# A change to a kernel

A Trainium2 kernel in raw Bass. Each change is traced through the code before it is run; then its result is given, and at the end why.

## The inputs

From the reference program:

~~~python
D_MODEL = 1024
BATCH = 1
SEQ = 512
DEPTH = 2
GRID_W = 64
CTX_LEN = 256
HEAD_DIM = 64
SCALE = HEAD_DIM ** -0.5
ROPE_HALF = HEAD_DIM // 2
ROPE_FREQS = HEAD_DIM // 4
ROPE_THETA = 10000.0
Q_BLOCK = 128
A_HEADS = 8
A_KV_HEADS = 2
B_HEADS = 8
B_KV_HEADS = 2
WINDOW = 128
C_HEADS = 8
NA_ROWS = 8
NA_COLS = 16
D_HEADS = 8
DECAY_LORA = 64
ICLR_LORA = 64
GATE_LORA = 128
GN_EPS = 64e-5
RMS_EPS = 1e-6
NEG_INF = -1e30
FFN_HIDDEN = -(-8 * D_MODEL // (3 * 256)) * 256
A_Q = A_HEADS * HEAD_DIM
A_KV = A_KV_HEADS * HEAD_DIM
B_Q = B_HEADS * HEAD_DIM
B_KV = B_KV_HEADS * HEAD_DIM
C_W = C_HEADS * HEAD_DIM
D_W = D_HEADS * HEAD_DIM
EVEN_WIDTHS = (A_Q, A_KV, A_KV, B_Q, B_KV, B_KV)
EVEN_IN = A_Q + 2 * A_KV + B_Q + 2 * B_KV
EVEN_MIX = A_Q + B_Q
D_SHIFT_W = 3 * D_W + DECAY_LORA + ICLR_LORA + GATE_LORA
ODD_IN = 3 * C_W + D_SHIFT_W
ODD_MIX = C_W + D_W
N_EVEN = (DEPTH + 1) // 2
N_ODD = DEPTH // 2
_first_inputs = first_inputs
_narrow_inputs = first_inputs
N_MOD = 6
def setup_inputs(seed=0):
    out = dict(first_inputs(seed))
    for name, value in second_inputs(seed + 1).items():
        if name != "x":
            out[name + "_2"] = value
    return out
def setup_inputs(seed=0):
    import zlib
    import numpy as np
    out = dict(_drawn_inputs(seed))
    spreads = {}
    factors = {'rpb_c': 3.354, 'ln_x_b': 2.758, 'norm_g_2': 3.632, 'ssd_conv_b_2': 7.589, 'ssd_d_2': 8.0}
    for name, (base, spread) in spreads.items():
        noise = np.random.default_rng([zlib.crc32(name.encode()), seed]).standard_normal(out[name].shape)
        drawn = base * np.exp(spread * noise) if base else spread * noise
        out[name] = jnp.asarray(drawn.astype(out[name].dtype))
    for name, factor in factors.items():
        out[name] = (out[name] * factor).astype(out[name].dtype)
    return out
~~~

## The kernel

This version passes the check below. Parts that the changes do not touch are left out, as marked.

~~~python
from contextlib import ExitStack, contextmanager
from dataclasses import dataclass
import numpy as np
import concourse.bass as bass
from concourse import mybir
F32 = mybir.dt.float32
F32R = mybir.dt.float32r
ALU = mybir.AluOpType
ACT = mybir.ActivationFunctionType
AX = mybir.AxisListType.X
P = 128
D = 1024
KD = D // P
CTX = 256
LAT = 512
TOK = CTX + LAT
# ... lines 17 to 31 left out
    def sb(name, shape, dt=F32):
        return ctx.enter_context(nc.sbuf_tensor(f"{name}_{nc.next_id()}", shape, dt))
    def ps(name, shape):
        return ctx.enter_context(nc.psum_tensor(f"{name}_{nc.next_id()}", shape, F32))
# ... lines 36 to 39 left out
        self.hi, self.lo = sb(f"{name}_hi", shape, F32R), sb(f"{name}_lo", shape, F32R)
# ... lines 41 to 52 left out
        self.hi, self.lo = hi, lo
# ... lines 54 to 57 left out
def steps_of(eng, n, body):
    for i in range(min(n, 2)):
        body(i, i, True)
    if n // 2 > 1:
        with eng.Fori(1, n // 2) as t:
            for slot in range(2):
                body(2 * t + slot, slot, False)
    if n % 2 and n > 2:
        body(n - 1, 0, False)
# ... lines 67 to 125 left out
        self.lo = 0 if self.both else CTX
# ... lines 127 to 143 left out
def stream(nc, xT, ones, lay, h, hidden, phases, norms, source=None, taps=None, mu=None):
    phases = planned(phases)
    kinds = {p.kind for p in phases}
    lo = lay.lo
    wide = slice(lo, TOK)
    conv, shift = "conv" in kinds, "shift" in kinds
    W = TOK + (8 if conv else 4)
    Z0 = {0: 2, CTX: CTX + 6} if conv else {0: 1, CTX: CTX + 3}
    MARGIN = 4 if conv else 2
# ... lines 153 to 159 left out
    with ExitStack() as ctx:
        sb, ps = memory(nc, ctx)
# ... lines 162 to 165 left out
        square = [sb(f"square{j}", [P, TOK]) for j in range(2)]
# ... lines 167 to 179 left out
        with stage(nc, *names) as (block, *sems):
# ... lines 181 to 192 left out
                def load(p, i, s):
                    for j in range(2):
                        if not (p.g0 == 0 and is_step(i, 0)):
                            sp.wait_ge(S["w_ready"], 2 * i + (2 * p.g0 + j - 1))
                        sp.dma_start(staged[:, 0:p.KT, j * P:(j + 1) * P],
                                     p.w[:, :, bass.ds(i * p.stride + p.cols[j], P)]).then_inc(w_landed[j], 16)
# ... lines 199 to 332 left out
                def step(q, i, s):
                    p, ahead = phases[q], following(q, i)
                    if ahead:
                        split_hi(*ahead, 1 - s)
                    if is_step(i, 0) and p.stats >= 0:
                        root(p)
                    finish(p, i, s)
# ... lines 340 to 342 left out
            def _(dve):
# ... lines 344 to 379 left out
                def scaled(p, s, j, into, sem, amount):
# ... lines 381 to 475 left out
                def step(q, i, s):
                    p, ahead = phases[q], following(q, i)
                    if ahead:
                        split_lo(*ahead, 1 - s)
                    if is_step(i, 0) and p.stats >= 0:
                        inverse(p)
                    finish(p, i, s)
# ... lines 483 to 520 left out
                def step(p, i, s):
                    if p.kind == "residual" and p.feeds >= 0:
                        for j in range(2):
                            accumulate(i, j, p.feeds, is_step(2 * i + j, 0))
                    if USED[p.kind] == "in_used":
                        store(p, i, s)
# ... lines 527 to 532 left out
def load_tokens(nc, xT, ident, parts):
    jobs = [(src, t, c0 + t) for src, c0 in parts for t in range(0, src.shape[0], P)]
    with ExitStack() as ctx:
        sb, ps = memory(nc, ctx)
        rows = [sb(f"rows{i}", [P, D]) for i in range(len(jobs))]
        turned = [ps(f"turned{i}", [P, 4, P]) for i in range(4)]
# ... lines 539 to 563 left out
def columns(nc, ident, jobs):
    jobs = [(dst, vec, w) for dst, vec, *rest in jobs for w in [rest[0] if rest else P]]
    with ExitStack() as ctx:
        sb, ps = memory(nc, ctx)
        rows = [sb(f"rows{i}", [64, P]) for i in range(len(jobs))]
        turned = [ps(f"turned{i}", [P, 64]) for i in range(2)]
# ... lines 570 to 589 left out
def modulation_rows(nc, w, cond, rows):
# ... lines 591 to 593 left out
    with ExitStack() as ctx:
        sb, ps = memory(nc, ctx)
# ... lines 596 to 598 left out
        with stage(nc, *(f"w_ready{s}" for s in range(3)), *(f"stored{s}" for s in range(3)), "row_ready", "row_copied") as (
# ... lines 600 to 608 left out
            def _(sp):
                def load(t, s, first):
                    if not first:
                        sp.wait_ge(row_ready, 3 * t + (s - 2))
                    sp.dma_start(wbuf[s][:], wr[:, :, bass.ds((3 * t + s) * NC, NC)]).then_inc(w_ready[s], 16)
# ... lines 614 to 625 left out
            def _(dve):
                def copy(t, s, first):
                    dve.wait_ge(row_ready, 3 * t + (s + 1))
                    if not first:
                        dve.wait_ge(stored[s], 16 * t)
                    nc.vector.tensor_copy(row[s][:], acc[s][:]).then_inc(row_copied, 1)
# ... lines 632 to 642 left out
        sb, _ = memory(nc, ctx)
# ... lines 644 to 650 left out
def rms_scale(nc, xT, ones, gain):
    with ExitStack() as ctx:
        sb, ps = memory(nc, ctx)
        square = sb("square", [P, KD, LAT])
        rstd, std, eps = sb("rstd", [P, LAT]), sb("std", [P, LAT]), sb("eps", [P, 1])
        total = ps("total", [P, LAT])
# ... lines 657 to 683 left out
def store_tokens(nc, xT, ident, out):
    with ExitStack() as ctx:
        sb, ps = memory(nc, ctx)
        rows = [sb(f"rows{i}", [P, D]) for i in range(LAT // P)]
        turned = [ps(f"turned{i}", [P, 4, P]) for i in range(4)]
# ... lines 689 to 710 left out
def rope(nc, src, dst, row0, tiles, consts, gains=None):
    block_ones, cos, sin = consts
    with ExitStack() as ctx:
        sb, ps = memory(nc, ctx)
        plain = [sb(f"plain{s}", [P, TOK]) for s in range(2)]
        swapped = [sb(f"swapped{s}", [P, TOK]) for s in range(2)]
        square = [sb(f"square{s}", [P, TOK]) for s in range(2)]
        std = [sb(f"std{s}", [P, TOK]) for s in range(2)]
        rstd = [sb(f"rstd{s}", [P, TOK]) for s in range(2)]
        turned = [sb(f"turned{s}", [P, TOK]) for s in range(2)]
        other = [sb(f"other{s}", [P, TOK]) for s in range(2)]
        eps = sb("eps", [P, 1])
        total = [ps(f"total{s}", [P, 1024]) for s in range(2)]
        with stage(nc, "loaded0", "loaded1", "eps_set", "squared", "summed", "std_ready", "rstd_ready", "parts",
# ... lines 725 to 729 left out
            def _(sp):
                def load(i, s, first):
                    if not first:
                        sp.wait_ge(ready, i - 1)
                    sp.dma_start(plain[s][:], src[bass.ds(i * P + row0, P), :]).then_inc(loaded[s], 16)
                    for h in range(4):
                        sp.dma_start(swapped[s][32 * h:32 * h + 32, :],
                                     src[bass.ds(i * P + (row0 + 32 * (h ^ 1)), 32), :]).then_inc(loaded[s], 16)
# ... lines 738 to 808 left out
def attention(nc, ident, heads, qk, q_row, k_row, per_kv, v, v_row, mix, mix_row, queries, scale,
# ... lines 810 to 814 left out
    with ExitStack() as ctx:
        sb, ps = memory(nc, ctx)
# ... lines 817 to 826 left out
        top, ntop, esink, total, den, rden = stats
# ... lines 828 to 840 left out
        with stage(nc, "loaded0", "loaded1", "w_loaded0", "w_loaded1", "mod_copied", "mod_stored0", "mod_stored1", "v_turned", "v_ready", "raw_ready", "masked",
# ... lines 842 to 860 left out
            def _(sp):
                def load(h, s, last):
                    after(sp, raw_ready, (h - 1) * QT)
                    kv = h if per_kv == 1 else h // per_kv
                    sp.dma_start(qT[s][:, q_from:TOK], qk[bass.ds(h * HD + q_row, HD), q_from:TOK]).then_inc(loaded[s], 16)
                    sp.dma_start(kT[s][:], qk[bass.ds(kv * HD + k_row, HD), :]).then_inc(loaded[s], 16)
                    sp.dma_start(vT[s][:], v[bass.ds(kv * HD + v_row, HD), :]).then_inc(loaded[s], 16)
                    if rpb:
                        for r in range(2):
                            sp.dma_start(hankel[s][64 * r:64 * r + 64, :, :],
                                         bass.AP(rpb[0].tensor, h * (15 * 127) + (1 - r) * 127,
                                                 [[1, 64], [127, 14], [1, 64]])).then_inc(loaded[s], 16)
                    if beside:
                        after(sp, mod_copied, h - 1)
                        sp.dma_start(wbuf[s][:], w_mod[:, :, bass.ds(h * MN, MN)]).then_inc(w_loaded[s], 16)
                heads_of(sp, heads, load)
            @block.tensor
            def _(pe):
# ... lines 879 to 920 left out
                def head(h, s, last):
# ... lines 922 to 929 left out
                    for q in range(QT):
                        ahead, behind, turned = (tile_at(h, s, last, q + i) for i in (1, -1, -2))
# ... lines 932 to 950 left out
            def _(dve):
# ... lines 952 to 991 left out
                def head(h, s, last):
# ... lines 993 to 996 left out
                    for q in range(QT):
                        ahead, behind, turned = (tile_at(h, s, last, q + i) for i in (1, -1, -2))
# ... lines 999 to 1064 left out
def even_mixer(nc, ident, proj, rot, mix, consts, gains, window, sinks, beside=(None, None)):
# ... lines 1066 to 1072 left out
CH = 64
NCH = TOK // CH
def rwkv_features(nc, mixed, w2, a2, g2, cols, block_ones, reset, arrays, dec, bonus, gate):
    (kk_c, ka_c, rk_c, w0_c, a0_c) = cols
    with ExitStack() as ctx:
        sb, ps = memory(nc, ctx)
# ... lines 1079 to 1082 left out
        kk, sq, nrm, rr = sb("kk", [P, TOK]), sb("sq", [P, TOK]), sb("nrm", [P, TOK]), sb("rr", [P, TOK])
# ... lines 1084 to 1093 left out
        with stage(nc, "lora_loaded", "lora_ready", "loaded0", "loaded1", "zw_ready", "za_ready", "sig_ready", "kk_squared",
# ... lines 1095 to 1108 left out
            def _(sp):
# ... lines 1110 to 1112 left out
                def load(m, s, first):
                    if not (type(m) is int and m < 2):
                        sp.wait_ge(tail_ready, m - 1)
                        sp.wait_ge(gate_ready, m - 1)
                    for n, t in enumerate((r[s], k[s], v[s])):
                        sp.dma_start(t[:], mixed[bass.ds(m * P + n * RW, P), :]).then_inc(loaded[s], 16)
                    sp.dma_start(ws[s][:], w2.rearrange("d l n -> l d n")[:, :, bass.ds(m * P, P)]).then_inc(loaded[s], 16)
                    sp.dma_start(asl[s][:], a2.rearrange("d l n -> l d n")[:, :, bass.ds(m * P, P)]).then_inc(loaded[s], 16)
                    sp.dma_start(gs[s][:], g2[:, bass.ds(m * P, P)]).then_inc(loaded[s], 16)
# ... lines 1122 to 1246 left out
def rwkv_chunks(nc, ident, masks, arrays, mixed, chunks):
    H = RW // P
    LEV = 5
    with ExitStack() as ctx:
        sb, ps = memory(nc, ctx)
# ... lines 1252 to 1275 left out
        with stage(nc, *names) as (block, *sems):
# ... lines 1277 to 1290 left out
            def _(sp):
                def load(i, s, first):
                    if not first:
                        sp.wait_ge(S["y_c"], 2 * i - 2)
                        sp.wait_ge(S["f_c"], 2 * i - 2)
                    cols = bass.ds(i * CH, CH)
                    for d in range(2):
                        for dst, name in ((ar[s][d][:, :, 0, :], "alpha"), (ar[s][d][:, :, 1, :], "rho"),
                                          (be[s][d][:], "beta"), (ka[s][d][:], "kappa")):
                            sp.dma_start(dst, dv(name, d)[:, :, cols]).then_inc(loaded[s], 16)
                    sp.dma_start(vf[s][:], mixed[2 * RW:3 * RW, :].rearrange("(h k) t -> k h t", k=P)[:, :, cols]
                                 ).then_inc(loaded[s], 16)
# ... lines 1303 to 1481 left out
                def step(i, s, first):
                    fresh = first and s == 0
                    for d in range(2):
                        wait(pool, "lt_ready", i, d)
                        if not fresh:
                            wait_last(pool, "lx_p", i, d, LEV)
                        for n in range(1, LEV + 1):
                            op = nc.gpsimd.tensor_tensor(lev[d][n][:], lt[d][:], wide(masks[:, d, 3 + n, :]), ALU.mult)
                        op.then_inc(S["levels"], 1)
                    for d in range(2):
                        wait(pool, "y_c", i, d)
                        wait(pool, "f_c", i, d)
                        wait(pool, "h_c", i, d)
                        wait(pool, "g_c", i, d)
                        pool.dma_start(chunks[d, bass.ds(i, 1)].rearrange("o p a n -> (o p) a n"),
                                       res[d][:].rearrange("p a h c -> p a (h c)")).then_inc(stored[d], 16)
# ... lines 1498 to 1500 left out
def rwkv_recurrence(nc, chunks, dec, ys):
# ... lines 1502 to 1504 left out
    with ExitStack() as ctx:
        sb, ps = memory(nc, ctx)
# ... lines 1507 to 1513 left out
        with stage(nc, "dec_loaded", "loaded0", "loaded1", "cleared", "grown_p", "y_p", "grown_c", "state_ready", "y_c",
# ... lines 1515 to 1527 left out
            def _(sp):
                for d in range(2):
                    sp.dma_start(wc[d][:], dec[d].rearrange("(h k) n -> k h n", k=P)).then_inc(dec_loaded, 16)
                def load(i, s, latent, first):
                    if not first:
                        sp.wait_ge(y_c, 2 * i - 2)
                        sp.wait_ge(state_ready, 2 * i - 2)
                    for d in range(2):
                        sp.dma_start(res[s][d][:].rearrange("p a h c -> p a (h c)"),
                                     chunks[d, bass.ds(order(i, d, latent), 1)].rearrange("o p a n -> (o p) a n")
                                     ).then_inc(loaded[s], 16)
# ... lines 1539 to 1564 left out
                def step(i, s, latent, first):
                    for d in range(2):
                        dve.wait_ge(grown_p, 2 * i + (d + 1))
                        nc.vector.tensor_tensor(grown[d][:], g_ps[d][:], res[s][d][:, 2], ALU.add).then_inc(grown_c, 1)
                        dve.wait_ge(grown_c, 2 * i + (d + 1))
                        dve.wait_ge(y_p, 2 * i + (d + 1))
                        dve.sem_inc(passed, 1)
                        w = wc[d][:, :, bass.ds(order(i, d, latent), 1)].to_broadcast([P, H, HD])
                        nc.vector.tensor_tensor(state[d][:], grown[d][:], w, ALU.mult).then_inc(state_ready, 1)
                    for d in range(2):
                        if latent and not (type(i) is int and i < CC + 2):
                            dve.wait_ge(stored[s], (i - s) * 16 - 32 * (CC // 2))
                        nc.vector.tensor_tensor(y[s][d][:], y_ps[d][:], res[s][d][:, 3], ALU.add).then_inc(y_c, 1)
# ... lines 1578 to 1589 left out
def rwkv_readout(nc, ys, block_ones, ln_w, ln_b, bonus, gate, mix, row0):
    TILES = RW // P
    with ExitStack() as ctx:
        sb, ps = memory(nc, ctx)
        y = [[sb(f"y{s}{n}", [P, LAT]) for n in range(4)] for s in range(2)]
        total, centred, square, std, out = ([sb(f"{n}{s}", [P, LAT]) for s in range(2)]
# ... lines 1596 to 1599 left out
        with stage(nc, "eps_set", "loaded0", "loaded1", "total_ready", "mean_ready", "square_ready", "centred_ready", "var_ready", "std_ready",
# ... lines 1601 to 1605 left out
            def _(sp):
                def load(i, s, first):
                    if not first:
                        sp.wait_ge(ready, i - 1)
                    for n, src in enumerate((ys[0], ys[1], bonus, gate)):
                        sp.dma_start(y[s][n][:], src[bass.ds(i * P, P), :]).then_inc(loaded[s], 16)
# ... lines 1612 to 1614 left out
                def step(i, s, first):
                    pe.wait_ge(total_ready, i + 1)
                    nc.tensor.matmul(mean_ps[s][:], block_ones[:], total[s][:], start=True, stop=True).then_inc(mean_ready, 1)
                    pe.wait_ge(square_ready, i + 1)
                    nc.tensor.matmul(var_ps[s][:], block_ones[:], square[s][:], start=True, stop=True).then_inc(var_ready, 1)
# ... lines 1620 to 1623 left out
                def step(i, s, first):
                    act.wait_ge(centred_ready, i + 1)
                    nc.scalar.activation(square[s][:], centred[s][:], ACT.Square).then_inc(square_ready, 1)
                    act.wait_ge(var_ready, i + 1)
                    nc.scalar.activation(std[s][:], var_ps[s][:], ACT.Sqrt, bias=eps[:, 0:1], scale=1.0 / HD).then_inc(std_ready, 1)
# ... lines 1629 to 1652 left out
            def _(pool):
                def store(i, s, first):
                    pool.wait_ge(ready, i + 1)
                    pool.dma_start(mix[bass.ds(i * P + row0, P), CTX:TOK], out[s][:]).then_inc(stored[s], 16)
# ... lines 1657 to 1659 left out
GH, GK, GV = 4, 64, 128
GKW, GVW = GH * GK, GH * GV
AB_V, AB_LR, AB_Q, AB_R, AB_U, AB_G = 256, 768, 800, 1056, 1568, 2080
def gla_features(nc, proj, gate_w, gate_b, reset, arrays, dec):
    jobs = [(m, d) for m in range(2) for d in range(2)]
    with ExitStack() as ctx:
        sb, ps = memory(nc, ctx)
# ... lines 1667 to 1669 left out
        ones = sb("one", [P, 1])
        mag, low, la, c, e, c1, e1, up, down, rest = (sb(n, [P, TOK]) for n in (
# ... lines 1672 to 1675 left out
        with stage(nc, "loaded", "one_set", "z_ready", "low_ready", "mag_ready", "ln_ready", "features", "sums_ready", "exps_ready",
# ... lines 1677 to 1679 left out
            def _(sp):
                for d in range(2):
                    sp.dma_start(lr[d][:], proj[AB_LR + 16 * d:AB_LR + 16 * d + 16, :]).then_inc(loaded, 16)
                sp.dma_start(gw[:], gate_w.rearrange("d l n -> l d n")).then_inc(loaded, 16)
                for m in range(2):
                    sp.dma_start(k[m][:], proj[m * P:(m + 1) * P, :]).then_inc(loaded, 16)
                    sp.dma_start(q[m][:], proj[AB_Q + m * P:AB_Q + (m + 1) * P, :]).then_inc(loaded, 16)
# ... lines 1687 to 1698 left out
            def _(act):
                act.wait_ge(one_set, 1)
                for i, (m, d) in enumerate(jobs):
# ... lines 1702 to 1707 left out
                    nc.scalar.activation(mag[:], mag[:], ACT.Ln, bias=ones[:, 0:1]).then_inc(ln_ready, 1)
                    act.wait_ge(sums_ready, i + 1)
                    if i:
                        act.wait_ge(ready, i)
# ... lines 1712 to 1719 left out
            def _(dve):
                done = Chain(dve, features, 7)
                nc.vector.memset(ones[:], 1.0).then_inc(one_set, 1)
                cv, ev = (t[:].rearrange("p (n c) -> p n c", c=CH) for t in (c, e))
                dve.wait_ge(loaded, 112)
                for i, (m, d) in enumerate(jobs):
# ... lines 1726 to 1729 left out
                    nc.vector.tensor_scalar(low[:], zp[i % 2][:, 0:TOK], col, 0.0, ALU.add, ALU.min).then_inc(low_ready, 1)
# ... lines 1731 to 1737 left out
                    total = cv[:, :, CH - 1:CH].to_broadcast([P, NCH, CH])
# ... lines 1739 to 1751 left out
                    nc.vector.tensor_tensor(outs[2][:], k[m][:], rest[:], ALU.mult).then_inc(ready, 1)
            @block.gpsimd
            def _(pool):
                for i, (m, d) in enumerate(jobs):
                    pool.wait_ge(ready, i + 1)
# ... lines 1757 to 1761 left out
def gla_chunks(nc, ident, masks, arrays, proj, dec, ys):
    with ExitStack() as ctx:
        sb, ps = memory(nc, ctx)
# ... lines 1765 to 1770 left out
        state, scaled = two("state", [GK, GH, GV]), two("scaled", [GK, GH, GV])
# ... lines 1772 to 1777 left out
        with stage(nc, "dec_loaded", "loaded0", "loaded1", "cleared", "sc_p", "v_p", "sc_c", "kr_c", "vt_c", "grown_p",
# ... lines 1779 to 1791 left out
            def _(sp):
                for d in range(2):
                    sp.dma_start(wc[d][:], dec[d].rearrange("(h k) n -> k h n", k=GK)).then_inc(dec_loaded, 16)
                def load(i, s, latent, first):
                    if not first:
                        sp.wait_ge(o_p, 2 * i - 2)
                        sp.wait_ge(v_p, 2 * i - 2)
                    for d in range(2):
                        cols = bass.ds(order(i, d, latent) * CH, CH)
                        for n in range(3):
                            sp.dma_start(kqr[s][d][:, n], arrays[d, n].rearrange("(h k) t -> k h t", k=GK)[:, :, cols]
                                         ).then_inc(loaded[s], 16)
                        sp.dma_start(vf[s][d][:], proj[AB_V:AB_V + GVW, :].rearrange("(h v) t -> v h t", v=GV)[:, :, cols]
                                     ).then_inc(loaded[s], 16)
# ... lines 1806 to 1844 left out
            def _(act):
                def step(i, s, latent, first):
                    fresh = first and s == 0
                    for d in range(2):
                        act.wait_ge(sc_c, 2 * i + (d + 1))
                        if not fresh:
                            act.wait_ge(grown_p, 2 * i + (d - 1))
                        nc.scalar.copy(kr[d][:], b_ps[d][:, 1]).then_inc(kr_c, 1)
                        act.wait_ge(v_p, 2 * i + (d + 1))
                        nc.scalar.copy(vt[d][:], v_ps[d][:]).then_inc(vt_c, 1)
                    for d in range(2):
                        act.wait_ge(o_p, 2 * i + (d + 1))
                        if not first:
                            act.wait_ge(stored[s], (i - s) * 16)
                        nc.scalar.copy(o[s][d][:], o_ps[d][:]).then_inc(o_c, 1)
                both_phases(act, step)
            @block.vector
            def _(dve):
# ... lines 1863 to 1865 left out
                def step(i, s, latent, first):
# ... lines 1867 to 1873 left out
                    for d in range(2):
# ... lines 1875 to 1880 left out
                        nc.vector.tensor_tensor(scaled[d][:], state[d][:], w, ALU.mult).then_inc(scaled_c, 1)
                    for d in range(2):
# ... lines 1883 to 1885 left out
                        nc.vector.tensor_tensor(state[d][:], scaled[d][:], g_ps[d][:], ALU.add).then_inc(state_c, 1)
# ... lines 1887 to 1897 left out
def gla_readout(nc, ys, ones, gain, proj, mix):
    with ExitStack() as ctx:
        sb, ps = memory(nc, ctx)
        y0, y1, r, square, std, out = ([sb(f"{n}{s}", [P, TOK]) for s in range(2)] for n in ("y0", "y1", "r", "sq", "std", "out"))
        eps = sb("eps", [P, 1])
        total = [ps(f"total{s}", [P, 1024]) for s in range(2)]
        with stage(nc, "eps_set", "loaded0", "loaded1", "sum_ready", "squared", "summed", "std_ready", "silu_ready",
# ... lines 1905 to 1909 left out
            def _(sp):
                def load(i, s, first):
                    if not first:
                        sp.wait_ge(ready, i - 1)
                    for dst, src in ((y0[s], ys[0][bass.ds(i * P, P), :]), (y1[s], ys[1][bass.ds(i * P, P), :]),
                                     (r[s], proj[bass.ds(i * P + AB_R, P), :])):
                        sp.dma_start(dst[:], src).then_inc(loaded[s], 16)
                steps_of(sp, GH, load)
            @block.tensor
            def _(pe):
                def step(i, s, first):
                    pe.wait_ge(squared, i + 1)
                    for t0, tn in ((0, 512), (512, 256)):
                        mm = nc.tensor.matmul(total[s][:, t0:t0 + tn], ones[:], square[s][:, t0:t0 + tn], start=True, stop=True)
                    mm.then_inc(summed, 1)
                steps_of(pe, GH, step)
            @block.scalar
            def _(act):
                act.wait_ge(eps_set, 1)
                def step(i, s, first):
                    act.wait_ge(sum_ready, i + 1)
                    nc.scalar.activation(square[s][:], y0[s][:], ACT.Square).then_inc(squared, 1)
                    nc.scalar.activation(r[s][:], r[s][:], ACT.Silu).then_inc(silu_ready, 1)
                    act.wait_ge(summed, i + 1)
                    nc.scalar.activation(std[s][:], total[s][:, 0:TOK], ACT.Sqrt, bias=eps[:, 0:1], scale=1.0 / GV).then_inc(std_ready, 1)
                steps_of(act, GH, step)
            @block.vector
            def _(dve):
                done = Chain(dve, read_step, 2)
                nc.vector.memset(eps[:], EPS).then_inc(eps_set, 1)
                def step(i, s, first):
                    done.start(i)
                    dve.wait_ge(loaded[s], 48 if first else (i - s) * 24 + 48)
                    nc.vector.tensor_tensor(y0[s][:], y0[s][:], y1[s][:], ALU.add).then_inc(sum_ready, 1)
                    dve.wait_ge(std_ready, i + 1)
                    done(nc.vector.reciprocal(std[s][:], std[s][:]))
                    done(nc.vector.tensor_tensor(y0[s][:], y0[s][:], std[s][:], ALU.mult))
                    dve.wait_ge(silu_ready, i + 1)
                    if not first:
                        dve.wait_ge(stored[s], (i - s) * 8)
                    nc.vector.scalar_tensor_tensor(out=out[s][:], in0=y0[s][:], scalar=gain[:, bass.ds(i, 1)], in1=r[s][:],
                                                   op0=ALU.mult, op1=ALU.mult).then_inc(ready, 1)
                steps_of(dve, GH, step)
            @block.gpsimd
            def _(pool):
                def store(i, s, first):
                    pool.wait_ge(ready, i + 1)
# ... lines 1957 to 1960 left out
def gmlp(nc, ident, ones, proj, spatial_w, spatial_b, gain, mix):
    G = 4
    NT = TOK // P
    parts = ((0, 512), (512, 256))
    with ExitStack() as ctx:
        sb, ps = memory(nc, ctx)
        u, v = sb("u", [P, G, TOK]), sb("v", [P, G, TOK])
        square = sb("square", [P, G, TOK])
        mean, std, vt = sb("mean", [P, TOK]), sb("std", [P, TOK]), sb("vt", [P, NT, P])
# ... lines 1970 to 1972 left out
        turned = ps("turned", [P, 1024])
        mixed = ps("mixed", [P, 1024])
        with stage(nc, "loaded", "eps_set", "gelu_ready", "summed", "mean_ready", "centred", "squared", "squares_summed", "std_ready",
# ... lines 1976 to 1979 left out
            def _(sp):
                for dst, row in ((v, AB_G), (u, AB_U)):
                    sp.dma_start(dst[:], proj[row:row + G * P, :].rearrange("(g p) t -> p g t", p=P)).then_inc(loaded, 16)
# ... lines 1983 to 1985 left out
            def _(act):
# ... lines 1987 to 1989 left out
                for g in range(G):
                    act.wait_ge(centred, g + 1)
                    nc.scalar.activation(square[:, g, :], v[:, g, :], ACT.Square).then_inc(squared, 1)
                act.wait_ge(eps_set, 1)
                act.wait_ge(squares_summed, 1)
                nc.scalar.activation(std[:], sums[:, 0:TOK], ACT.Sqrt, bias=eps[:, 0:1], scale=1.0 / (G * P)).then_inc(std_ready, 1)
                act.wait_ge(w_turned, 1)
                nc.scalar.copy(wt[:], mixed[:, 0:G * P]).then_inc(w_ready, 1)
                for g in range(G):
# ... lines 1999 to 2001 left out
                    nc.scalar.copy(vt[:], turned[:, 0:TOK]).then_inc(v_ready, 1)
            @block.tensor
            def _(pe):
# ... lines 2005 to 2012 left out
                mm.then_inc(summed, 1)
                pe.wait_ge(squared, G)
# ... lines 2015 to 2033 left out
            def _(dve):
# ... lines 2035 to 2037 left out
                dve.wait_ge(summed, 1)
                nc.vector.tensor_scalar(mean[:], sums[:, 0:TOK], 1.0 / (G * P), None, ALU.mult).then_inc(mean_ready, 1)
                dve.wait_ge(mean_ready, 1)
                for g in range(G):
                    nc.vector.tensor_tensor(v[:, g, :], v[:, g, :], mean[:], ALU.subtract).then_inc(centred, 1)
# ... lines 2043 to 2050 left out
                for g in range(G):
                    dve.wait_ge(mixed_ready, g + 1)
                    dve.wait_ge(squared, G)
# ... lines 2054 to 2057 left out
                    nc.vector.tensor_tensor(u[:, g, :], u[:, g, :], square[:, g, :], ALU.mult).then_inc(ready, 1)
            @block.gpsimd
            def _(pool):
                pool.wait_ge(ready, G)
                pool.dma_start(mix[GVW:GVW + G * P, :].rearrange("(g p) t -> p g t", p=P), u[:]).then_inc(stored, 16)
                pool.wait_ge(stored, 16)
SI, SG, SH, SN = 2048, 4, 8, 128
GW = SI // SG
SC = 128
NSC = TOK // SC
SCC = CTX // SC
SSD_B, SSD_C, SSD_DT, SSD_Z = 2048, 2560, 3072, 3136
def ssd_steps(nc, ident, proj, dt_bias, a_log, reset, by_token, acum):
    R = 2 * SG * SH
    nac, eac, dtt, drt = by_token
    with ExitStack() as ctx:
        sb, ps = memory(nc, ctx)
        raw, mag, dt, da, c, e, rest = (sb(n, [R, TOK]) for n in ("raw", "mag", "dt", "da", "c", "e", "rest"))
        bias, a, one = sb("bias", [R, 1]), sb("a", [R, 1]), sb("one", [R, 1])
        turned = [ps(f"turned{n}", [P, NSC, R]) for n in range(3)]
        with stage(nc, "loaded", "act_step", "act_turned", "dve_step", "sums_ready", "rest_ready", "all_ready", "turned_ready",
# ... lines 2079 to 2081 left out
            def _(sp):
                sp.dma_start(raw[:], proj[SSD_DT:SSD_DT + R, :]).then_inc(loaded, 16)
# ... lines 2084 to 2089 left out
            def _(act):
# ... lines 2091 to 2100 left out
                act.wait_ge(turned_ready, 3)
# ... lines 2102 to 2126 left out
            def _(pe):
                pe.wait_ge(all_ready, 1)
                for n, src in enumerate((c, dt, rest)):
                    for k in range(NSC):
                        tr = nc.tensor.transpose(turned[n][:, k, :], src[:, k * SC:(k + 1) * SC], ident[0:R, 0:R])
                    tr.then_inc(turned_ready, 1)
def ssd_groups(nc, ident, mask, by_token, acum, xbc, skip, ys):
# ... lines 2134 to 2138 left out
    with ExitStack() as ctx:
        sb, ps = memory(nc, ctx)
# ... lines 2141 to 2152 left out
        with stage(nc, *names) as (block, *sems):
# ... lines 2154 to 2164 left out
            def _(sp):
                def load(g, first):
# ... lines 2167 to 2171 left out
                    sp.dma_start(xf[:], xbc[bass.ds(g * GW, GW), :].rearrange("(k p) t -> p k t", p=P)).then_inc(S["loaded"], 16)
# ... lines 2173 to 2232 left out
            def _(act):
                def group(g, first):
# ... lines 2235 to 2252 left out
                    for w, (d, j, c) in enumerate(work):
# ... lines 2254 to 2260 left out
                        if j >= SCC:
# ... lines 2262 to 2266 left out
                            for h in range(SH):
                                op = nc.scalar.activation(decay[d][:, h], shifted[d][:, h], ACT.Exp,
                                                          bias=nac[:, c, bass.ds(g * SH + (d * (SG * SH) + h), 1)])
# ... lines 2270 to 2273 left out
            def _(pool):
# ... lines 2275 to 2300 left out
                def store(g, m):
# ... lines 2302 to 2308 left out
                    pool.dma_start(ys[d][(c - SCC) * SC:(c - SCC + 1) * SC, bass.ds(g * GW, GW)],
                                   y[d][:].rearrange("p h v -> p (h v)")).then_inc(stored[d], 16)
                groups(pool, group)
                for d in range(2):
                    pool.wait_ge(stored[d], 16 * SG * (NSC - SCC))
# ... lines 2314 to 2351 left out
                        V.tensor_tensor(off[d][:], off_ps[d][:], spread(heads_of(eac, c, g, d), HD), ALU.mult).then_inc(S["off_c"], 1)
                        dve.wait_ge(S["off_c"], mm_n + 1)
                        dve.wait_ge(S["diag_p"], mm_n + 1)
                        if not (first and m < 2):
                            dve.wait_ge(stored[d], (g * len(LATW) + (m - d)) * 8)
                        V.tensor_tensor(y[d][:], off[d][:], diag_ps[d][:], ALU.add).then_inc(S["y0_c"], 1)
                        if d == 0:
                            dve.wait_ge(S["y0_c"], mm_n + 1)
                            dve.wait_ge(S["dx_c"], g * (NSC - SCC) + (m // 2 + 1))
                            V.tensor_tensor(y[d][:], y[d][:], dx[:], ALU.add).then_inc(S["y_c"], 1)
                        m += 1
                def fade(g, w, d, j, mm_n):
                    k = g * (NW - 2) + w
                    dve.wait_ge(S["last_c"], k + 1)
                    if w >= 2:
                        dve.wait_ge(S["state_c"], k - 1)
                    V.tensor_tensor(faded[d][:], state[d][:], spread(last[d][:], HD), ALU.mult).then_inc(S["faded_c"], 1)
                    dve.wait_ge(S["faded_c"], k + 1)
                    dve.wait_ge(S["grow_p"], k + 1)
                    if mm_n is not None:
                        dve.wait_ge(S["off_p"], mm_n + 1)
                    V.tensor_tensor(state[d][:], faded[d][:], grow_ps[d][:], ALU.add).then_inc(S["state_c"], 1)
                groups(dve, group)
def ssd_readout(nc, ident, ones, ys, proj, gain, out):
# ... lines 2376 to 2389 stand in the diff
                std_ready, rstd_ready, scaled, hi_ready, ready):
# ... lines 2391 to 2463 stand in the diff
def gates_of(modT, which):
    return modT[:, KD * which:KD * (which + 1), :]
def load_tables(nc, jobs):
    with stage(nc, "loaded") as (block, loaded):
        @block.sync
        def _(sp):
            for dst, src in jobs:
                sp.dma_start(dst[:], src).then_inc(loaded, 16)
            sp.wait_ge(loaded, 16 * len(jobs))
def on_lanes(vec, n):
    return vec.rearrange("(o n) -> o n", o=1).to_broadcast([P, n])
def build(nc, a, out):
    def dram(name, shape):
        return nc.dram_tensor(name, shape, F32, kind="Internal").ap()
    proj = dram("proj", (5184, TOK))
    mix = dram("mix", (D, TOK))
    rot = dram("rot", (1536, TOK))
    mixed = dram("mixed", (1792, TOK))
    rwkv_arrays = dram("rwkv_arrays", (2, 4, RW, TOK))
    rwkv_dec = dram("rwkv_dec", (2, RW, NCH))
    bonus, gate = dram("bonus", (RW, LAT)), dram("gate", (RW, LAT))
    rwkv_ch = dram("rwkv_ch", (2, NCH, P, 4, RW // 2))
    rwkv_ys = dram("rwkv_ys", (2, RW, LAT))
# ... lines 2487 to 2489 left out
    xbc, acum = dram("xbc", (3072, TOK)), dram("acum", (2 * SG * SH, TOK))
    ssd_ys = dram("ssd_ys", (2, LAT, SI))
    with ExitStack() as ctx:
        sb, _ = memory(nc, ctx)
        xT = sb("xT", [P, KD, TOK])
        ident, ones, block_ones = sb("ident", [P, P]), sb("ones", [P, P]), sb("block_ones", [P, P])
        load_tables(nc, [(ident, a["identity"]), (ones, a["all_ones"]), (block_ones, a["block_ones"])])
        def conditions(c, c_ctx, w_mod, b_mod, gains, final):
            cond_cols, cond = sb("cond_cols", [P, 2 * KD]), sb("cond", [P, KD, 32])
            last_gain = sb("last_gain", [P, KD])
            gain = [sb(f"gain{i}", [P, KD]) for i in range(2 * LAYERS)]
            b_cols = [sb(f"b_cols{i}", [P, 6 * KD]) for i in range(LAYERS)]
            modT = [sb(f"modT{i}", [P, 6 * KD, 2]) for i in range(LAYERS)]
            columns(nc, ident, [(cond_cols[:, 0:KD], c), (cond_cols[:, KD:2 * KD], c_ctx), (last_gain, final)]
                    + list(zip(gain, gains)) + [(b_cols[i], b_mod[i]) for i in range(LAYERS)])
# ... lines 2505 to 2513 left out
            return gain, last_gain, [(w_mod[i], cond, dram(f"mod_rows_{nc.next_id()}", (2, 6 * D)), b_cols[i], modT[i])
# ... lines 2515 to 2523 left out
        def out_phases(w, x, modT, lay, x_sem):
            kinds = [Phase("residual", rows_of(w[k0 * P:(k0 + KD) * P, :]), (0, P), 2 * P, 4,
                           Part(x.hi[:, k0:k0 + KD, :], x.lo[:, k0:k0 + KD, :]), lay.plain, lay.streams,
# ... lines 2527 to 2537 left out
        def stored(h, w, col0, ncols, lay, lat_only=False, **more):
            spans, streams = (lay.lat_normed, lay.lat_streams) if lat_only else (lay.normed, lay.streams)
            return Phase("store", rows_of(w), (col0, col0 + P), 2 * P, ncols // (2 * P), h, spans, streams, dram=proj, rows=col0, **more)
        def narrow(h, w, col0, kept, lay):
            return Phase("store", rows_of(w), (col0, col0 + P), 2 * P, 1, h, lay.normed, lay.streams, dram=proj, rows=col0,
# ... lines 2543 to 2553 left out
        def ssd_in(h, stats):
            w = a["ssd_w_in_2"][0]
            return [Phase("conv", rows_of(w), (0, P), 2 * P, 12, h, BOTH.normed, BOTH.streams, dram=xbc, stats=stats,
                          x_base=KD * stats), narrow(h, w, SSD_DT, 64, BOTH), stored(h, w, SSD_Z, SI, BOTH, lat_only=True)]
        def first_in(modT, gain, phases_of):
            with ExitStack() as inner:
                h = Halves(memory(nc, inner)[0], "h", [P, KD, BOTH.width])
                stream(nc, xT, ones, BOTH, h, None, phases_of(h, 0), [(modT, gain, SHIFT_MIX, SCALE_MIX, False)])
        def between(modT, gain, w_out, w_ffn, next_modT, next_gain, phases_of, by_column=False, **more):
            with ExitStack() as inner:
# ... lines 2564 to 2567 left out
                stream(nc, xT, ones, BOTH, h, hidden, phases + phases_of(h, 1),
                       [(modT, gain, SHIFT_FFN, SCALE_FFN, False), (next_modT, next_gain, SHIFT_MIX, SCALE_MIX, by_column)],
                       source=mix, **more)
        def last_of_block(modT, gain, w_out, w_ffn, final, hidden=None):
            with ExitStack() as inner:
# ... lines 2573 to 2575 left out
                hidden = hidden or Halves(sb, "hidden", [P, KD, LAT])
                phases = out_phases(w_out, hidden, modT, ONLY_LAT, "x_ready" if source is not None else "")
                stream(nc, xT, ones, ONLY_LAT, h, hidden, phases + ffn_phases(h, hidden, *w_ffn, modT, ONLY_LAT),
                       [(modT, gain, SHIFT_FFN, SCALE_FFN, False)], source=source)
            rms_scale(nc, xT, ones, final)
# ... lines 2581 to 2642 left out
        first = conditions(a["c"][0], a["c_ctx"], a["w_mod"], a["b_mod"],
                           [a["norm_mix"][0], a["norm_ffn"][0], a["norm_mix"][1], a["norm_ffn"][1]], a["norm_out"])
# ... lines 2645 to 2648 left out
        gain, last_gain, mods = first
# ... lines 2650 to 2660 left out
        gain, last_gain, mods = second
# ... lines 2662 to 2702 left out
        before, pos = (j < t, t) if d == 0 else (j > t, 63 - t)
# ... lines 2704 to 2751 left out
~~~

## The check

Each version is built for the chip and then run in the instruction-level simulator with its race detector on. The run must end, and the outputs must be finite and agree with the reference within bounds. A version can fail by a data race, a semaphore race, a deadlock, NaN or inf, wrong values, a read of memory that it has not written, or a refusal by the build. The simulator fills memory that was never written with NaN and refuses most reads of bytes that still belong to an earlier tile.

## Change 1, to the kernel above

~~~diff
--- before.py
+++ after.py
@@ -2376,14 +2376,15 @@
     T = GW // P
     with ExitStack() as ctx:
         sb, ps = memory(nc, ctx)
-        y0, y1, z, gated, square = ([sb(f"{n}{s}", [P, 4, 512]) for s in range(2)] for n in ("y0", "y1", "z", "gated", "sq"))
+        y0, y1, z = ([sb(f"{n}{s}", [P, 4, 512]) for s in range(2)] for n in ("y0", "y1", "z"))
+        scaled_rows = [sb(f"scaled_rows{s}", [P, T, LAT]) for s in range(2)]
+        gated, square = sb("gated", [P, T, LAT]), sb("square", [P, T, LAT])
         std = [sb(f"std{s}", [P, LAT]) for s in range(2)]
         eps = sb("eps", [P, 1])
-        scaled_rows = sb("scaled_rows", [P, T, LAT])
         turned = [ps(f"turned{t}", [P, LAT]) for t in range(T)]
+        total = [ps(f"total{s}", [P, LAT]) for s in range(2)]
         def row_order(tile):
             return tile.rearrange("p (r c) -> p c r", c=64)
-        total = [ps(f"total{s}", [P, LAT]) for s in range(2)]
         with stage(nc, "eps_set", "loaded0", "loaded1", "sum_ready", "turned_ready", "silu_ready", "gated_ready", "squared",
                    "summed", "std_ready", "rstd_ready", "scaled", "hi_ready", "ready") as (
                 block, eps_set, loaded0, loaded1, sum_ready, turned_ready, silu_ready, gated_ready, squared, summed,
@@ -2391,73 +2392,90 @@
             loaded = (loaded0, loaded1)
             @block.sync
             def _(sp):
-                def load(g, s, first):
-                    if not first:
-                        sp.wait_ge(gated_ready, T * g - T)
+                for g in range(SG):
+                    s = g % 2
+                    if g >= 2:
+                        sp.wait_ge(turned_ready, T * (g - 1))
+                        sp.wait_ge(gated_ready, T * (g - 1))
                     for dst, d in ((y0[s], 0), (y1[s], 1)):
-                        sp.dma_start(dst[:], ys[d].rearrange("(n p) f -> p n f", p=P)[:, :, bass.ds(g * GW, GW)]).then_inc(loaded[s], 16)
-                    sp.dma_start(z[s][:], proj[bass.ds(g * GW + SSD_Z, GW), CTX:TOK].rearrange("(k p) t -> p k t", p=P)).then_inc(loaded[s], 16)
-                steps_of(sp, SG, load)
+                        sp.dma_start(dst[:], ys[d].rearrange("(n p) f -> p n f", p=P)[:, :, g * GW:(g + 1) * GW]).then_inc(loaded[s], 16)
+                    sp.dma_start(z[s][:], proj[SSD_Z + g * GW:SSD_Z + (g + 1) * GW, CTX:TOK].rearrange("(k p) t -> p k t", p=P)
+                                 ).then_inc(loaded[s], 16)
             @block.tensor
             def _(pe):
-                def step(g, s, first):
+                for g in range(SG):
+                    s = g % 2
                     pe.wait_ge(sum_ready, g + 1)
                     for k in range(T):
-                        if not (first and s == 0):
-                            pe.wait_ge(gated_ready, T * g + (k - T + 1))
+                        if g:
+                            pe.wait_ge(gated_ready, T * (g - 1) + k + 1)
                         for n in range(4):
                             tr = nc.tensor.transpose(turned[k][:, n * P:(n + 1) * P], y0[s][:, n, k * P:(k + 1) * P], ident[:])
                         tr.then_inc(turned_ready, 1)
-                    if not first:
+                    if g >= 2:
                         pe.wait_ge(std_ready, g - 1)
                     pe.wait_ge(squared, g + 1)
                     for k in range(T):
-                        mm = nc.tensor.matmul(total[s][:], ones[:], square[s][:, k, :], start=(k == 0), stop=(k == T - 1))
+                        mm = nc.tensor.matmul(total[s][:], ones[:], square[:, k, :], start=(k == 0), stop=(k == T - 1))
                     mm.then_inc(summed, 1)
-                steps_of(pe, SG, step)
             @block.scalar
             def _(act):
+                def high(g):
+                    act.wait_ge(scaled, T * g + T)
+                    nc.scalar.copy(out.hi[:, T * g:T * g + T, :], scaled_rows[g % 2][:]).then_inc(hi_ready, 1)
                 act.wait_ge(eps_set, 1)
-                def step(g, s, first):
-                    act.wait_ge(loaded[s], 48 if first else (g - s) * 24 + 48)
+                for g in range(SG):
+                    s = g % 2
+                    act.wait_ge(loaded[s], 48 * (g // 2 + 1))
                     nc.scalar.activation(z[s][:], z[s][:], ACT.Silu).then_inc(silu_ready, 1)
+                    if g:
+                        high(g - 1)
+                        act.wait_ge(summed, g)
                     act.wait_ge(gated_ready, T * g + T)
-                    if not first:
-                        act.wait_ge(summed, g - 1)
-                    nc.scalar.activation(square[s][:], gated[s][:], ACT.Square).then_inc(squared, 1)
+                    nc.scalar.activation(square[:], gated[:], ACT.Square).then_inc(squared, 1)
                     act.wait_ge(summed, g + 1)
-                    if not first:
-                        act.wait_ge(ready, g - 1)
+                    if g >= 2:
+                        act.wait_ge(rstd_ready, g - 1)
+                        act.wait_ge(scaled, T * (g - 1))
                     nc.scalar.activation(std[s][:], total[s][:], ACT.Sqrt, bias=eps[:, 0:1], scale=1.0 / GW).then_inc(std_ready, 1)
-                steps_of(act, SG, step)
+                high(SG - 1)
             @block.vector
             def _(dve):
+                def add(g):
+                    s = g % 2
+                    dve.wait_ge(loaded[s], 48 * (g // 2 + 1))
+                    nc.vector.tensor_tensor(y0[s][:], y0[s][:], y1[s][:], ALU.add).then_inc(sum_ready, 1)
+                def low(g):
+                    dve.wait_ge(hi_ready, g + 1)
+                    nc.vector.tensor_tensor(out.lo[:, T * g:T * g + T, :], scaled_rows[g % 2][:],
+                                            out.hi[:, T * g:T * g + T, :].bitcast(F32), ALU.subtract).then_inc(ready, 1)
                 nc.vector.memset(eps[:], EPS).then_inc(eps_set, 1)
-                def step(g, s, first):
-                    dve.wait_ge(loaded[s], 48 if first else (g - s) * 24 + 48)
-                    nc.vector.tensor_tensor(y0[s][:], y0[s][:], y1[s][:], ALU.add).then_inc(sum_ready, 1)
+                add(0)
+                for g in range(SG):
+                    s = g % 2
                     dve.wait_ge(silu_ready, g + 1)
-                    if not first:
-                        dve.wait_ge(ready, g - 1)
+                    if g:
+                        dve.wait_ge(squared, g)
+                        dve.wait_ge(scaled, T * g)
                     for k in range(T):
-                        dve.wait_ge(turned_ready, T * g + (k + 1))
-                        nc.vector.tensor_tensor(gated[s][:, k, :], turned[k][:], z[s][:, k, :], ALU.mult).then_inc(gated_ready, 1)
+                        dve.wait_ge(turned_ready, T * g + k + 1)
+                        nc.vector.tensor_tensor(gated[:, k, :], turned[k][:], z[s][:, k, :], ALU.mult).then_inc(gated_ready, 1)
+                    if g + 1 < SG:
+                        add(g + 1)
+                    if g:
+                        low(g - 1)
                     dve.wait_ge(std_ready, g + 1)
                     nc.vector.reciprocal(std[s][:], std[s][:]).then_inc(rstd_ready, 1)
                     dve.wait_ge(rstd_ready, g + 1)
+                    dve.wait_ge(gated_ready, T * g + T)
+                    if g >= 2:
+                        dve.wait_ge(ready, g - 1)
                     for k in range(T):
                         nc.vector.scalar_tensor_tensor(
-                            out=row_order(scaled_rows[:, k, :]), in0=gated[s][:, k, :].rearrange("p (c r) -> p c r", r=8),
-                            scalar=gain[:, bass.ds(T * g + k, 1)], in1=std[s][:].rearrange("p (c r) -> p c r", r=8),
+                            out=row_order(scaled_rows[s][:, k, :]), in0=gated[:, k, :].rearrange("p (c r) -> p c r", r=8),
+                            scalar=gain[:, T * g + k:T * g + k + 1], in1=std[s][:].rearrange("p (c r) -> p c r", r=8),
                             op0=ALU.mult, op1=ALU.mult).then_inc(scaled, 1)
-                    dve.wait_ge(scaled, T * g + T)
-                    hi = out.hi[:, bass.ds(T * g, T), :]
-                    nc.vector.tensor_copy(hi, scaled_rows[:]).then_inc(hi_ready, 1)
-                    dve.wait_ge(hi_ready, g + 1)
-                    nc.vector.tensor_tensor(out.lo[:, bass.ds(T * g, T), :], scaled_rows[:], hi.bitcast(F32), ALU.subtract
-                                            ).then_inc(ready, 1)
-                    dve.wait_ge(ready, g + 1)
-                steps_of(dve, SG, step)
+                low(SG - 1)
 LAYERS = 2
 GATE_MIX, GATE_FFN = 2, 5
 SHIFT_MIX, SCALE_MIX, SHIFT_FFN, SCALE_FFN = 0, 1, 3, 4
~~~

### Trace

1. Hunks, in order.
 - Buffers: `gated` and `square` drop from two slots to one `[P, T, LAT]`, and `scaled_rows` grows from one to two. The definitions of `total` and `row_order` swap places.
 - sync: an unrolled loop with waits on `turned_ready` and `gated_ready`.
 - tensor: unrolled; `square[:, k, :]` is single.
 - scalar: gains `high(g)`, which writes `out.hi`, and new waits on `summed`, `rstd_ready` and `scaled`.
 - vector: `add(g+1)` is hoisted and `low(g-1)` deferred. The `hi` copy leaves, together with its waits `scaled >= T*g + T` and `ready >= g + 1`.

2. Space and shapes. T = GW/P = 4. One `[P,4,512]` fp32 tile is 8 KiB per partition. Before there were 10 tiles plus one `scaled_rows`, 88 KiB. After there are 6 + 2 + 1 + 1 = 10 tiles, 80 KiB. PSUM holds four `turned` and two `total` tiles of 512 fp32, one 2 KiB bank each, six of eight. The rows reach SSD_Z + 4*512 = 3136 + 2048 = 5184, exactly the rows of `proj`. `out.hi[:, 12:16, :]` is the last slice, the same range as `bass.ds(T*g, T)` reached.

3. Does a load overwrite a live slot? Trips g=0 and g=1 write fresh slots. At g=2, SP waits `turned_ready >= 4` and `gated_ready >= 4`. All four groups of transposes of g=0 have then read `y0[0]`. They themselves waited on `sum_ready >= 1`, so `add(0)` is done with `y1[0]`. The four products of g=0 are done with `z[0]`. At g=3 the numbers are 8 and 8, for slot 1. The slots are free in each case.

4. Can `loaded[s]` be met by the wrong increments? Each g adds 3*16 = 48. Readers wait for 48, 48, 96, 96. The page on DMA in the Trainium skill warns that two DMAs in flight on one semaphore can fill each other's count. Here the g=2 DMAs issue only after `gated_ready >= 4`, which needs `silu_ready >= 1` (ACT has passed its wait for 48) and comes after `add(0)` on DVE. Among the three DMAs of one g, only the full 48 is awaited. Each other semaphore is incremented by one engine, and the thresholds follow its program order.

5. PE. At g=1, k=0 it waits `gated_ready >= 1`, the product of g=0 that read `turned[0]`; k=3 waits 4. At g=3, k=3 it waits 12. Bank `turned[k]` is therefore never written while DVE reads it. Within a k only the last transpose increments, and the TensorE page says matmuls complete in program order. `total[s]` at g=2 waits `std_ready >= 1`, the Sqrt of g=0 on that bank; g=3 waits 2. Each accumulation starts with `start=(k == 0)` in its own bank.

6. Is the single `square` overwritten while PE reads it? ACT at g=1 waits `summed >= 1` before the Square; at g=3 it waits 3. The `summed` increment sits on the last matmul of the previous g. PE reads only after `squared >= g+1`. Closed both ways.

7. Is the single `gated` overwritten too early? DVE at g=1 waits `squared >= 1` (ACT has read gated of g=0) and `scaled >= 4` (its own four products of g=0 have read it); at g=3, 3 and 12. The read in `scalar_tensor_tensor` waits `gated_ready >= 4g+4`, and `std_ready >= g+1` also stands behind it through Square and the matmuls. Both sides are covered.

8. `scaled_rows` and `out`. At g=0 DVE writes slot 0 and raises `scaled` to 4. ACT at g=1 runs `high(0)` after `scaled >= 4`, writes `out.hi[:, 0:4]`, and raises `hi_ready` to 1. DVE at g=1 runs `low(0)` after `hi_ready >= 1`; that also proves the `scaled_rows[0]` writes complete, which replaces the removed wait. At g=2 DVE rewrites slot 0 after `ready >= 1`, so `low(0)` and the copy before it have finished. At g=3, `ready >= 2` covers slot 1. The last pair is `high(3)` on `scaled >= 16` and `low(3)` on `hi_ready >= 4`, both reading slot 1.

9. `std[s]`. ACT at g=2 waits `rstd_ready >= 1` and `scaled >= 4` before writing `std[0]`, so the in-place reciprocal and its four readers are finished. For g=3 the values are 2 and 8. DVE reads after `rstd_ready >= g+1`. The same-engine hazard that the VectorE page describes is closed by that wait.

10. Could the new order deadlock? DVE at g=0: the products, `add(1)` (slot 1 loads freely), then `std_ready >= 1`, which needs Square(0), matmul(0) and Sqrt(0), none waiting on later DVE work. ACT at g=1: Silu(1), then `high(0)` on `scaled >= 4`, reached at the end of DVE trip 0; then `gated_ready >= 8`. DVE at g=1: `squared >= 1`, transposes of g=1 (`sum_ready >= 2` from trip 0), products, `add(2)` on `loaded0 >= 96` (SP needs only counts of 4), `low(0)` on a copy already issuable, then `std_ready >= 2`. At g=3 there is no `add`; `low(2)` needs `high(2)`, which ACT runs on `scaled >= 12` from trip 2. The tail `high(3)` needs only `scaled >= 16`. No cycle.

11. Operands. `nc.scalar.copy` goes SBUF to SBUF into float32r. That the value of `hi` may round differently from the DVE copy does not alter the split, since `lo` is computed from the `hi` actually stored. No new DVE instruction takes two PSUM tensors: the product reads one `turned` and one SBUF `z`. `row_order` gives `[P,64,8]` on the output, matching both inputs, as it did with the single tile.

12. End of the stage: the last `low(3)` has no wait on `ready` after it, whereas the old code had one. Does its write or increment escape? The body of `stage` is left out. The printed `rwkv_recurrence` likewise has a final `state_ready` increment with no consumer of that step's state visible. Nothing printed shows a stage exit that would leave it unordered; this remains the one unseen point.

13. Weighing. No fault was met on any traced trip. The riskiest new access is the cross-engine split, ACT writing `out.hi` from a slot that DVE refills two trips later; `dve.wait_ge(ready, g - 1)`, behind `dve.wait_ge(hi_ready, g + 1)` in `low`, closes it. The forecast is that the check passes, with a small residue for the stage exit.

Verdict before the run: it passes the check (chance of passing: 91 in 100).

### Result

The version passed the check. It also gave the right result on a Trainium2 chip.

## Why change 1 passed

A near version failed with a data race:

~~~text
RaceCondition: Single-core race (core 0)
WRITE(gated_38519) without proper synchronization with prior op READ(gated_38519) which is DVE instruction #3520, but this WRITE is only synchronized with DVE instructions through #3519.
[cut]
~~~

From that version to this one:

~~~diff
--- before.py
+++ after.py
@@ -2457,4 +2457,5 @@
                     if g:
                         dve.wait_ge(squared, g)
+                        dve.wait_ge(scaled, T * g)
                     for k in range(T):
                         dve.wait_ge(turned_ready, T * g + k + 1)
~~~

The riskiest place is the single `gated` tile. It replaces two slots, so each group's product writes bytes that the previous group's `scalar_tensor_tensor` read on the same engine. The line that keeps it right is `dve.wait_ge(scaled, T * g)`.

At g=1 it waits for 4, so all four reads of g=0 have completed before `gated[:, 0, :]` is written. At g=3 it waits for 12.

The near version lacks only that line. Its message names a write of `gated` against a read by DVE #3520, ordered only through #3519. Likely #3519 is the reciprocal, waited for by `rstd_ready`, and #3520 the k=0 read, the first one left unordered.

No other wait covers those reads in time. `squared >= g` proves only that ACT has read `gated`. The `low(g-1)` call, whose `hi_ready` wait depends on `scaled`, comes after the products. In the old kernel, two slots, `dve.wait_ge(scaled, T * g + T)` and the later `ready` waits protected the same pair.

The rule comes from the message: the checker does not take queue order on the vector engine as ordering for this overwrite. The Trainium skill's VectorE page measures missing waits only for reads after writes; it does not say that this overwrite harms a chip. The near version on a chip: not run. The passing version gave the right result there.

The trace in hindsight. The forecast was right. Step 7 decided it: it paired `squared >= 1` for ACT's read with `scaled >= 4` for the vector engine's own reads, and gave 3 and 12 at g=3, which recount correctly. Step 12 rested on the body of `stage`, which is left out, and on a likeness to `rwkv_recurrence`. The pass settles that doubt for this run: the last `low(3)` needed no `ready` wait after it.

To carry over. To carry over: when a two-slot buffer becomes one, check that the next write waits for every earlier reader, including reads by the writing engine itself; a semaphore from a reader on another engine, which has not itself waited for those reads, does not cover them.
